# A change to a kernel

A Trainium2 kernel in Tile for eight cores. Each change is traced through the code before it is run; then its result is given, and at the end why.

## The inputs

From the reference program:

~~~python
D_MODEL = 2048
BATCH = 1
SEQ = 256
DEPTH = 2
GRID_W = 64
CTX_LEN = 256
HEAD_DIM = 128
BLOCK = 128
ROPE_THETA = 10000.0
EPS = 1e-6
NEG_INF = -1e30
A_HEADS = 8
A_KV_HEADS = 2
A_GROUP = A_HEADS // A_KV_HEADS
WINDOW = 128
A_WIDTH = A_HEADS * HEAD_DIM
A_KV = A_KV_HEADS * HEAD_DIM
B_WIDTH = 1024
HYENA_ORDER = 2
HYENA_BANDS = 16
HYENA_EMB = 1 + 2 * HYENA_BANDS
HYENA_HID = 64
SHORT_CONV = 3
DECAY_TARGET = 1e-2
DECAY_MAX = abs(math.log(DECAY_TARGET)) / 0.3
DECAY_MIN = abs(math.log(DECAY_TARGET)) / 1.5
C_HEADS = 8
C_KV_HEADS = 2
C_GROUP = C_HEADS // C_KV_HEADS
C_WIDTH = C_HEADS * HEAD_DIM
C_KV = C_KV_HEADS * HEAD_DIM
M_HEADS = 8
Q_LORA = 512
KV_LORA = 256
NOPE_DIM = 128
ROPE_DIM = 64
V_DIM = 128
QK_DIM = NOPE_DIM + ROPE_DIM
M_WIDTH = M_HEADS * V_DIM
BRANCH = A_WIDTH + B_WIDTH
EVEN_SPLIT = (A_WIDTH, A_KV, A_KV, 3 * B_WIDTH, BRANCH)
ODD_SPLIT = (C_WIDTH, C_KV, C_KV, Q_LORA, KV_LORA, ROPE_DIM, BRANCH)
EVEN_IN = sum(EVEN_SPLIT)
~~~

The reference program's inputs, by name, type and shape, before any split over the cores:

~~~text
x: bfloat16 [1, 256, 2048]
c: bfloat16 [1, 2048]
ctx: bfloat16 [1, 256, 2048]
c_ctx: bfloat16 [2048]
ada_w: bfloat16 [2, 2048, 6144]
ada_b: bfloat16 [2, 6144]
norm_g: bfloat16 [2, 2048]
w_out: bfloat16 [2, 2048, 2048]
ev_w_in: bfloat16 [1, 2048, 6656]
ev_qn_g: bfloat16 [1, 128]
ev_kn_g: bfloat16 [1, 128]
ev_sink: bfloat16 [1, 8]
ev_conv_w: bfloat16 [1, 3, 3072]
ev_conv_b: bfloat16 [1, 3072]
hy_w1: bfloat16 [1, 33, 64]
hy_b1: bfloat16 [1, 64]
hy_f1: bfloat16 [1, 64]
hy_w2: bfloat16 [1, 64, 64]
hy_b2: bfloat16 [1, 64]
hy_f2: bfloat16 [1, 64]
hy_w3: bfloat16 [1, 64, 4096]
hy_bias: bfloat16 [1, 2, 1024]
od_w_in: bfloat16 [1, 2048, 4416]
od_qn_g: bfloat16 [1, 128]
od_kn_g: bfloat16 [1, 128]
od_cq_g: bfloat16 [1, 512]
od_ckv_g: bfloat16 [1, 256]
od_wuq: bfloat16 [1, 512, 1536]
od_wukv: bfloat16 [1, 256, 2048]
od_mq_g: bfloat16 [1, 192]
od_mk_g: bfloat16 [1, 192]
~~~

## The kernel

This version passes the check below. Parts that the changes do not touch are left out, as marked.

~~~python
import math
import numpy as np
import ml_dtypes
import concourse.bass as bass
from concourse import mybir
BF = mybir.dt.bfloat16
F32 = mybir.dt.float32
FR = mybir.dt.float32r
ALU = mybir.AluOpType
ACT = mybir.ActivationFunctionType
AX = mybir.AxisListType
CB = ("core_a", "core_b", "hbm")
G8 = [list(range(8))]
EPS = 1e-6
# ... lines 15 to 22 left out
def _tables():
    t = {}
    def rope(n_rot):
        pos = np.arange(L)
        row, col = (pos // 64).astype(np.float32), (pos % 64).astype(np.float32)
        nf = n_rot // 4
        inv = (10000.0 ** (-np.arange(nf, dtype=np.float32) / nf)).astype(np.float32)
        ang = np.concatenate([row[:, None] * inv, col[:, None] * inv], -1).astype(np.float32)
        c, s = np.cos(ang).T, np.sin(ang).T
        return np.stack([np.concatenate([c, c], 0), np.concatenate([s, s], 0)], 1).astype(np.float32)
# ... lines 33 to 38 left out
    def perm(n):
# ... lines 40 to 74 left out
def kernel(tc, ins, outs):
    nc = tc.nc
    V, S, P, T, DQ = nc.vector, nc.scalar, nc.gpsimd, nc.tensor, nc.sync
    pid = nc.partition_id()
    tabs = {k: nc.inline_tensor(v, name="tab_" + k) for k, v in _tables().items()}
    ds = bass.ds
    import contextlib
    es = contextlib.ExitStack()
    with es:
        cp = es.enter_context(tc.sbuf_pool(name="cp", bufs=1))
        wp = es.enter_context(tc.sbuf_pool(name="wp", bufs=1))
# ... lines 86 to 94 left out
        up = es.enter_context(tc.psum_pool(name="up", bufs=1))
# ... lines 96 to 98 left out
        def misc(shape=(128, 512), dt=F32):
            return mp.tile(list(shape), dt, name="misc", tag="misc")
        def mm(out, lhsT, rhs, start, stop):
            T.matmul(out, lhsT, rhs, start=start, stop=stop)
        def tmp(shape, dt, tag, bufs=None):
            return phase[1].tile(list(shape), dt, name=tag, tag=tag, bufs=bufs)
        I32 = mybir.dt.int32
        def weave(*gs):
            gs = list(gs)
            while gs:
                for g in list(gs):
                    if next(g, gs) is gs:
                        gs.remove(g)
        def rsqrt_g(dst, src, scale, n, p=128, its=2):
            if scale is None:
                x = src
            else:
                x = tmp((128, n), F32, f"rsx{n}", 2)[0:p]
                yield V.tensor_scalar(x, src, scale, EPS, op0=ALU.mult, op1=ALU.add)
            i = tmp((128, n), I32, f"rsi{n}", 2)[0:p]
            yield V.tensor_scalar(i, x.bitcast(I32), 1, None, op0=ALU.logical_shift_right)
            yield V.tensor_scalar(dst.bitcast(I32), i, -1.0, float(0x5F3759DF), op0=ALU.mult, op1=ALU.add)
            V.tensor_scalar(x, x, -0.5, None, op0=ALU.mult)
            a = tmp((128, n), F32, f"rsa{n}", 2)[0:p]
            for _ in range(its):
                yield V.tensor_tensor(a, dst, x, op=ALU.mult)
                yield V.tensor_tensor(a, a, dst, op=ALU.mult)
                yield V.scalar_tensor_tensor(dst, a, 1.5, dst, op0=ALU.add, op1=ALU.mult)
        def rsqrt(*a, **k):
            weave(rsqrt_g(*a, **k))
        def gathers(items):
            with tc.collective(replica_groups=G8, shared_outs=[d for d, _ in items], sems=len(items)) as cc:
                for i, (d, s) in enumerate(items):
                    cc.remote_dma_broadcast_einops(d, s, remote_sem=cc.sems[i], repeat="R p f -> S p R f")
                for i, (d, s) in enumerate(items):
                    cc.wait_inc(cc.sems[i], 16, acquire=[d])
# ... lines 135 to 145 left out
        S.dma_start(out=hw2[:], in_=ins["hy_w2"][0])
        zf = tmp((33, 256), F32, "zf")
        S.dma_start(out=zf[:], in_=tabs["zfeat"][:, :])
        hw1 = tmp((33, 64), BF, "hw1")
        S.dma_start(out=hw1[:], in_=ins["hy_w1"][0])
# ... lines 151 to 154 left out
        DQ.dma_start(out=ident[:], in_=tabs["ident"][:, :])
# ... lines 156 to 191 left out
        def w4(name, shape=(128, 16, 128)):
            return wp.tile(list(shape), BF, name=name, tag="w4", bufs=6)
# ... lines 194 to 208 left out
        DQ.dma_start(out=hw3[:], in_=ins["hy_w3"][0].rearrange("h (o n) -> h o n", o=4)[:, :, ds(pid * 128, 128)])
        dec = tmp((128, 2, 128), F32, "dec")
        DQ.dma_start(out=dec[:], in_=tabs["decay"][:, :, ds(pid * 128, 128)])
# ... lines 212 to 220 left out
        U0 = {(c, hl): wp.tile([128, 8, 512], BF, name=f"U0{c}{hl}", tag="u0" + "abcd"[2 * c + hl]) for c in range(2) for hl in range(2)}
        wod = ins["od_w_in"][0].rearrange("(k p) n -> p k n", p=128)
        w1a = [wp.tile([128, 4, 1024], BF, name=f"w1a{i}") for i in range(2)]
        def load_w1a(i):
            if i > 1:
                w1a.append(wp.tile([128, 4, 1024], BF, name=f"w1a{i}", tag=f"ob{i - 2}"))
            DQ.dma_start(out=w1a[i][:], in_=wod[:, 4 * i:4 * i + 4, 1024:2048])
        def w0tail():
# ... lines 229 to 243 left out
            for i in (1, 0):
                R["wo0"].insert(0, w4(f"wo0{i}", (128, 8, 256)))
                DQ.dma_start(out=R["wo0"][0][:], in_=ins["w_out"][0].rearrange("(k p) n -> p k n", p=128)[:, 8 * i:8 * i + 8, :])
            load_w1a(0)
            load_w1a(1)
        R = {"wo0": []}
        dft = wp.tile([128, 2, 512], FR, name="dft", tag="dft")
        idft = wp.tile([128, 4, 256], FR, name="idft", tag="idft")
        r128x = cp.tile([128, 2, 128], F32, name="r128x")
        perm = cp.tile([128, 128], F32, name="perm")
        r128 = cp.tile([128, 2, 256], F32, name="r128")
        sink = cp.tile([128, 1], BF, name="sink")
        mask = cp.tile([128, 2, 256], BF, name="mask")
        def stat_gather(ssl, name):
# ... lines 258 to 260 left out
            V.tensor_reduce(tot[:], SG[:].rearrange("p r i -> p i r"), axis=AX.X, op=ALU.add)
            r = cp.tile([128, 4], F32, name="rst" + name)
            rsqrt(r[:], tot[:], 1.0 / 2048, 4)
            return r
        def rows_bc(r, n=4, out=None):
            pb = out if out is not None else misc((128, 512))
            for i in range(n):
# ... lines 268 to 270 left out
                V.scalar_tensor_tensor(dl[:], identb[:], r[:, i:i + 1], dh[:], op0=ALU.mult, op1=ALU.subtract)
# ... lines 272 to 275 left out
        pc = misc((128, 32), BF)
# ... lines 277 to 281 left out
        V.tensor_tensor(scb[:, 1].rearrange("p s k -> p (s k)"), cs[:], scb[:, 0].rearrange("p s k -> p (s k)"), op=ALU.subtract)
        xown = cp.tile([128, 2, 512], BF, name="xown")
        pxo = misc((128, 2, 512), BF)
# ... lines 285 to 288 left out
        pva = misc((128, 2, 8), BF)
# ... lines 290 to 293 left out
        phv = misc((64, 4), BF)
# ... lines 295 to 302 left out
        def ada(l, part):
            pa = misc((128, 2, 2, 2))
# ... lines 305 to 309 left out
            S.copy(s[:], pa[:, :, 1, :])
            for c in range(2):
                V.scalar_tensor_tensor(r[:, c, :], pa[:, c, 0, :], vaT[:, c, 3 * l + part:3 * l + part + 1], s[:, c, :], op0=ALU.add, op1=ALU.add)
            if part == 1:
                for c in range(2):
                    V.tensor_scalar(r[:, c, :], r[:, c, :], 1.0, vaT[:, c, 6 + l:7 + l], op0=ALU.add, op1=ALU.mult)
# ... lines 316 to 329 left out
        for c in range(2):
            for hl in range(2):
                us[c, hl] = tmp((128, 512), BF, f"us{c}{hl}")
            for s in range(2):
                sl = slice(s * 256, s * 256 + 256)
                S.activation(us[c, 0][:, sl], xa[:, c, sl], ACT.Identity, bias=adar[0, 0][:, c, s:s + 1])
            for s in range(2):
                sl = slice(s * 256, s * 256 + 256)
                V.scalar_tensor_tensor(us[c, 1][:, sl], xa[:, c, sl], adar[0, 0][:, c, s:s + 1], us[c, 0][:, sl], op0=ALU.add, op1=ALU.subtract)
        gathers([(U0[c, hl][:], us[c, hl][:]) for c in range(2) for hl in range(2)])
        w0tail()
        wo0 = R["wo0"]
# ... lines 342 to 346 left out
        def sin_layer(ps, bi, fi):
            a = tmp((64, 256), F32, "sina")
            V.tensor_scalar(a[:], ps, hvT[:, bi:bi + 1], hvT[:, fi:fi + 1], op0=ALU.add, op1=ALU.mult)
            n = tmp((64, 256), F32, "sinn")
            V.tensor_scalar(n[:], a[:], 1.0 / TWO_PI, MAGIC, op0=ALU.mult, op1=ALU.add)
            V.tensor_scalar(n[:], n[:], MAGIC, None, op0=ALU.subtract)
            for cc_ in (C1, C2, C3):
                V.scalar_tensor_tensor(a[:], n[:], -cc_, a[:], op0=ALU.mult, op1=ALU.add)
# ... lines 355 to 360 left out
        PIECES = [(c, hl) for c in range(2) for hl in range(2)]
        def piece(ps, nm, pi, last=3, first=0):
            c, hl = PIECES[pi]
            for R in range(8):
                mm(ps[:], W0[nm][:, 2 * R + c, :], U0[c, hl][:, R, :], pi == first and R == 0, pi == last and R == 7)
        p1 = misc((64, 256))
# ... lines 367 to 370 left out
        p2 = misc((64, 256))
# ... lines 372 to 376 left out
        V.tensor_tensor(h2h[:, 1, :], h2[:], h2h[:, 0, :], op=ALU.subtract)
        piece(pz, "z", 1)
        piece(px1, "x1", 1)
        sd = tmp((128, 2, 2, 2, 128), FR, "sd")
        hab = tmp((128, 2, 2, 2, 128), FR, "hab")
        for c in range(2):
            ph = misc((128, 4, 128))
# ... lines 384 to 386 left out
            V.tensor_tensor(hd[:].rearrange("p o d c -> p (o d) c"), ph[:], dec[:, c:c + 1, :].to_broadcast([128, 4, 128]), op=ALU.mult)
# ... lines 388 to 390 left out
            V.tensor_tensor(sd[:, c, 0], hd[:, :, 0, :], hd[:, :, 1, :], op=ALU.add)
            V.tensor_tensor(sd[:, c, 1], hd[:, :, 0, :], hd[:, :, 1, :], op=ALU.subtract)
        piece(pz, "z", 2)
        piece(px1, "x1", 2)
        pn = misc((128, 2, 2, 128))
# ... lines 396 to 398 left out
        S.copy(hn[:], pn[:])
        hin = tmp((128, 2, 128), F32, "hin")
        V.tensor_tensor(hin[:], hn[:, :, 0, :], hn[:, :, 1, :], op=ALU.add)
# ... lines 402 to 404 left out
        pvb = misc((128, 32), BF)
# ... lines 406 to 411 left out
        def conv3(ps, si, o=None):
# ... lines 413 to 415 left out
            S.activation(o[:], pv, ACT.Identity, scale=taps[1], bias=vec("cb", si))
            V.scalar_tensor_tensor(o[:, :, 1:256], pv[:, :, 0:255], taps[0], o[:, :, 1:256], op0=ALU.mult, op1=ALU.add)
            V.scalar_tensor_tensor(o[:, :, 0:255], pv[:, :, 1:256], taps[2], o[:, :, 0:255], op0=ALU.mult, op1=ALU.add)
            return o
        z = conv3(pz, 2, wp.tile([128, 2, 256], F32, name="cvz", tag="oa"))
# ... lines 421 to 425 left out
        pny = misc((128, 2, 128))
# ... lines 427 to 435 left out
        S.copy(KD[:], KA[:])
        V.tensor_tensor(KD[0:1, 0], pny[0:1], hin[0:1], op=ALU.mult)
        next_phase("p2")
        def lc_tr(zt):
            pzt = misc((128, 2, 2, 128))
# ... lines 441 to 443 left out
            zT = tmp((128, 2, 256), FR, "zT")
            S.copy(zT[:], pzt[:].rearrange("p c s n -> p c (s n)"))
            return zT
        def lc_dft(zT, order):
# ... lines 448 to 451 left out
            Y = tmp((128, 4, 2, 128), FR, "Y")
            bc = lambda K: K[:, :, order:order + 1, :].to_broadcast([128, 2, 2, 128])
# ... lines 454 to 457 left out
            V.tensor_tensor(Y[:, 0:2], m1[:], m2[:], op=ALU.subtract)
# ... lines 459 to 462 left out
            V.tensor_tensor(Y[:, 2:4], m3[:], m4[:], op=ALU.add)
            return Y
        def lc_inv(Y, zt, order, xm, zname):
            py = misc((128, 2, 256))
# ... lines 467 to 470 left out
            V.scalar_tensor_tensor(zn[:], zt[:], vec("hb", order), py[:], op0=ALU.mult, op1=ALU.add)
            V.tensor_tensor(zn[:], zn[:], xm, op=ALU.mult)
            return zn
        def tokss(ps, n, d, r_name, its=2):
            sq = tmp((128, 512), FR, "sq")
            S.activation(sq[0:d, 0:n], ps, ACT.Square)
            pss = misc((128, 4, 2))
# ... lines 478 to 480 left out
            rsqrt(r[:, 0:n // 128], pss[:, 0:n // 128, 0], 1.0 / d, n // 128, its=its)
            return r
        def gained(ps, g, n, d=128):
            o = tmp((128, 512), F32, "hq", 2)
            S.activation(o[0:d, 0:n], ps, ACT.Copy, scale=g)
            return o
        def headnorm(ps, g, n, d=128):
            r = tokss(ps, n, d, "hnr")
            o = gained(ps, g, n, d)
# ... lines 490 to 492 left out
        def rope(o, n, tab, pm, d=128):
            pr = misc((128, 512))
            mm(pr[0:d, 0:n], pm, o[0:d, 0:n], True, True)
            m = tmp((128, 256), F32, "ropem")
            V.tensor_tensor(m[0:d, 0:n], pr[0:d, 0:n], tab[:, 1, :], op=ALU.mult)
            m2 = tmp((128, 256), F32, "ropem2")
            V.tensor_tensor(m2[0:d, 0:n], o[0:d, 0:n], tab[:, 0, :], op=ALU.mult)
            V.tensor_tensor(o[0:d, 0:n], m2[0:d, 0:n], m[0:d, 0:n], op=ALU.add)
        def split(dst, src):
            S.copy(dst[0], src)
            V.tensor_tensor(dst[1], src, dst[0], op=ALU.subtract)
        def gate(ps, n=512, tag="gate"):
            th = tmp((128, n), F32, "gth")
            S.activation(th[:, 0:n], ps, ACT.Tanh, scale=0.5)
            g = tmp((128, n), F32, tag)
            V.scalar_tensor_tensor(g[:, 0:n], th[:, 0:n], 1.0, ps, op0=ALU.add, op1=ALU.mult)
            return g
# ... lines 510 to 513 left out
        Y = lc_dft(zT, 0)
# ... lines 515 to 521 left out
        Y = lc_dft(zT, 1)
        piece(pgb, "gb", 3)
        gb = gate(pgb[:], tag="gateb")
# ... lines 525 to 528 left out
        for i, (c, hl) in enumerate(PIECES):
            for R in range(8):
                mm(pkk[:], W0["k"][:, 2 * R + c, :], U0[c, hl][:, R, ds(tb * 128, 128)], i == 0 and R == 0, i == 3 and R == 7)
        sqk = tmp((128, 128), FR, "sqk")
        S.activation(sqk[:], pkk[:], ACT.Square)
        kn = gained(pkk[:], vec("ek"), 128)
        for c in range(2):
            for R in range(8):
                mm(pvo[:], U0[c, 0][:, R, ds(tb * 128, 128)], W0["v"][:, 2 * R + c, :], c == 0 and R == 0, c == 1 and R == 7)
        kvs = tmp((128, 384), BF, "kvs")
        S.copy(kvs[:, 256:384], pvo[:])
        ob = lc_inv(Y, z2, 1, xg[:], "cv0")
        obhl = [tmp((128, 512), BF, f"obhl{i}") for i in range(2)]
        split((obhl[0][:], obhl[1][:]), ob[:].rearrange("p s t -> p (s t)"))
        OB = [wp.tile([128, 8, 512], BF, name=f"OB{i}", tag=f"ob{i}") for i in range(2)]
        KVG0 = wp.tile([128, 8, 384], BF, name="KVG0", tag="oa")
        gsets = [(OB[0][:], obhl[0][:]), (OB[1][:], obhl[1][:]), (KVG0[:], kvs[:])]
        cctx = tc.collective(replica_groups=G8, shared_outs=[d for d, _ in gsets], sems=3)
        cc = cctx.__enter__()
        for i in range(2):
            cc.remote_dma_broadcast_einops(gsets[i][0], gsets[i][1], remote_sem=cc.sems[i], repeat="R p f -> S p R f")
        pssk = misc((128, 2))
        mm(pssk[:], sqk[:], ones1[:, 0:2], True, True)
        rk = tmp((128, 1), F32, "rk")
        rsqrt(rk[:], pssk[:, 0:1], 1.0 / 128, 1)
# ... lines 554 to 559 left out
        rope(kn, 128, r128x, perm[:])
        split((kvs[:, 0:128], kvs[:, 128:256]), kn[:, 0:128])
        cc.remote_dma_broadcast_einops(gsets[2][0], gsets[2][1], remote_sem=cc.sems[2], repeat="R p f -> S p R f")
        for i in range(3):
            cc.wait_inc(cc.sems[i], 16, acquire=[gsets[i][0]])
        cctx.__exit__(None, None, None)
        piece(pq, "q", 3)
        qsc = cp.tile([128, 4], F32, name="qsc")
        V.tensor_scalar(qsc[:, 0:1], vec("eq"), 128 ** -0.5, None, op0=ALU.mult)
        V.tensor_scalar(qsc[:, 1:2], vec("oq"), 128 ** -0.5, None, op0=ALU.mult)
        V.tensor_scalar(qsc[:, 2:3], vec("mqn"), 192 ** -0.5, None, op0=ALU.mult)
        V.tensor_scalar(qsc[:, 3:4], vec("mqr"), 192 ** -0.5, None, op0=ALU.mult)
# ... lines 572 to 574 left out
        qn = gained(pq[:], qsc[:, 0:1], 512)
        sqq = tmp((128, 512), FR, "sq")
        S.activation(sqq[:], pq[:], ACT.Square)
        pga = acc()
        piece(pga, "ga", 0, 2)
        rope(qn, 256, r128, perm[:])
        qhl = tmp((128, 2, 512), BF, "qhl")
        split((qhl[:, 0, :], qhl[:, 1, :]), qn[:])
        pssq = misc((128, 4, 2))
        for i in range(4):
            mm(pssq[:, i, :], sqq[:, i * 128:(i + 1) * 128], ones1[:, 0:2], True, True)
        rq0 = tmp((128, 4), F32, "rq0")
        rsqrt(rq0[:], pssq[:, :, 0], 1.0 / 128, 4)
        piece(pga, "ga", 2, 2)
        ga = gate(pga[:], tag="gatea")
        ada(0, 2)
        ada(1, 1)
        load_ada(1, 0)
        load_ada(1, 2)
        w1r = wp.tile([128, 16, 320], BF, name="w1r", tag="w1r")
# ... lines 595 to 603 stand in the diff
        khl = tmp((128, 2, 512), BF, "khl")
        v0 = tmp((128, 4, 128), BF, "v0")
        for h in range(2):
            V.tensor_copy(khl[:, h, :].rearrange("p (r t) -> p r t", r=4), KVG0[:, ds(kvh * 4, 4), h * 128:(h + 1) * 128])
        V.tensor_copy(v0[:], KVG0[:, ds(kvh * 4, 4), 256:384])
        PASS = ((0, 0), (0, 1), (1, 0))
        def sm_max(ps, nk, nr, snk=None):
            m = tmp((128, 1), F32, "sm_m", 4)
# ... lines 612 to 618 left out
        def sm_exp(ps, nk, nm, r, snk=None):
            e = tmp((128, 512), BF, "sm_e", 3)
            zs = tmp((128, 2), F32, "sm_z", 4)
            S.activation(e[:, 0:nk], ps[:, 0:nk], ACT.Exp, bias=nm[:], scale=r, accum_out=zs[:, 0:1])
            if snk is not None:
                S.activation(zs[:, 1:2], snk[:, 0:1], ACT.Exp, bias=nm[:])
            return e, zs
        def sm_diag(zs, snk=None):
            if snk is not None:
                V.tensor_tensor(zs[:, 0:1], zs[:, 0:1], zs[:, 1:2], op=ALU.add)
# ... lines 629 to 636 left out
        def av(e, dg, nk, oT, q0, vch):
            pp = misc((128, 512))
# ... lines 639 to 647 left out
        def score0(qt):
# ... lines 649 to 651 left out
            for n_, (a, b) in enumerate(PASS):
# ... lines 653 to 664 left out
        def wout0(c, ob_, w, first, last):
            for R in range(8):
                mm(pys[c][:], w[:, R, c * 128:(c + 1) * 128], ob_[:, R, :], first and R == 0, last and R == 7)
# ... lines 668 to 671 left out
        nms.append(max0(sp[1], 1))
        ez.append(exp0(sp[1], nms[1], 1))
        dg0 = sm_diag(ez[0][1], nsk)
        wout0(0, OB[0], wo0[1], True, False)
        sp.append(score0(3))
        nms.append(max0(sp[2], 2))
        ez.append(exp0(sp[2], nms[2], 2))
        av0(ez[0][0], dg0, 0)
        dg1 = sm_diag(ez[1][1], nsk)
        nms.append(max0(sp[3], 3))
        ez.append(exp0(sp[3], nms[3], 3))
# ... lines 683 to 686 left out
        V.tensor_tensor(b1[:, :, 1, :], adar[1, 0][:], b1[:, :, 0, :], op=ALU.subtract)
        B1 = cp.tile([128, 8, 2, 4], BF, name="B1")
        OA = wp.tile([128, 8, 512], BF, name="OA", tag="oa")
        cctx = tc.collective(replica_groups=G8, shared_outs=[B1[:], OA[:]], sems=2)
        cc = cctx.__enter__()
        cc.remote_dma_broadcast_einops(B1[:].rearrange("p r c x -> p r (c x)"), b1[:].rearrange("p c h s -> p (c h s)"), remote_sem=cc.sems[0], repeat="R p f -> S p R f")
# ... lines 693 to 698 left out
        oa = tmp((128, 512), BF, "oa")
        V.tensor_tensor(oa[:], po[:], ga[:], op=ALU.mult)
        cc.remote_dma_broadcast_einops(OA[:], oa[:], remote_sem=cc.sems[1], repeat="R p f -> S p R f")
        for i, d in enumerate((B1[:], OA[:])):
            cc.wait_inc(cc.sems[i], 16, acquire=[d])
        cctx.__exit__(None, None, None)
        for c in range(2):
            for s in range(2):
# ... lines 707 to 731 stand in the diff
            return w1a[k // 4][:, k % 4, off:off + w] if off < 1024 else w1r[:, k, off - 1024:off - 1024 + w]
        TOFF = [(1024, 128), (1152, 128), (512, 128), (640, 128), (768, 128), (896, 128), (0, 128), (128, 128), (1280, 64), (256, 128), (384, 128)]
        pbias = up.tile([128, 14, 4], F32, name="pbias", tag="u0")
        def bias_mm(ps, wk, w):
            for k in range(16):
# ... lines 737 to 744 stand in the diff
        ut = wp.tile([128, 8, 2, 2, 2, 32], BF, name="ut", tag="u0d")
        ul = [tmp((128, 2, 256), BF, f"ul{i}") for i in range(2)]
        Utok = wp.tile([128, 8, 256], BF, name="Utok", tag="dft")
        UG = [wp.tile([128, 8, 512], BF, name=f"UG{i}", tag="u0" + "ca"[i]) for i in range(2)]
        SG1 = cp.tile([128, 8, 4], F32, name="SG1")
        ss1 = cp.tile([128, 4], F32, name="ss1")
        cctx = tc.collective(replica_groups=G8, shared_outs=[Utok[:], SG1[:], UG[0][:], UG[1][:]], sems=4)
        cc = cctx.__enter__()
        wout0(0, OA, wo0[0], False, True)
        wout0(1, OA, wo0[0], False, True)
        SL = [slice(0, 256), slice(256, 512)]
        for c in range(2):
            for s in range(2):
                V.scalar_tensor_tensor(ha[:, c, SL[s]], pys[c][:, SL[s]], gA[:, c, s:s + 1], xA[:, c, SL[s]], op0=ALU.mult, op1=ALU.add)
            for s in range(2):
                src = ha[:, c, SL[s]].rearrange("p (S t) -> p S t", S=8)
                S.copy(ut[:, :, c, 0, s, :], src)
                V.tensor_tensor(ut[:, :, c, 1, s, :], src, ut[:, :, c, 0, s, :], op=ALU.subtract)
            if c == 1:
                cc.remote_dma_broadcast_einops(Utok[:], ut[:].rearrange("p S c h s t -> p S (c h s t)"), remote_sem=cc.sems[0], rearrange="R p S f -> S p R f")
# ... lines 765 to 772 stand in the diff
                mm(pss[:, i, :], sq1[:, c, i * 128:(i + 1) * 128], ones1[:, 0:2], c == 0, c == 1)
        V.tensor_copy(ss1[:], pss[:, :, 0])
        cc.remote_dma_broadcast_einops(SG1[:].rearrange("p r i -> p r i"), ss1[:], remote_sem=cc.sems[1], repeat="R p f -> S p R f")
        for c in range(2):
            S.copy(ul[0][:, c, :].rearrange("p (S t) -> p S t", S=8), ut[:, :, c, 0, 0, :])
            V.tensor_copy(ul[1][:, c, :].rearrange("p (S t) -> p S t", S=8), ut[:, :, c, 1, 0, :])
        for i in range(2):
            cc.remote_dma_broadcast_einops(UG[i][:], ul[i][:].rearrange("p c t -> p (c t)"), remote_sem=cc.sems[2 + i], repeat="R p f -> S p R f")
# ... lines 781 to 787 stand in the diff
        def bias_sum(a, b, p=128):
            S.copy(blo[0:p, a:b, :], pbias[0:p, a:b, 2:4])
# ... lines 790 to 799 stand in the diff
        mkv_v = KSa[:, 0:256].rearrange("p (a h t) -> p a h t", a=2, h=2)
        mq_v = KSa[:, 256:512].rearrange("p (a h t) -> p a h t", a=4, h=2)
        ks_v = KSb[:, 0:256].rearrange("p (a h t) -> p a h t", a=2, h=2)
        vs_v = KSb[:, 256:384].rearrange("p (a t) -> p a t", a=2)
        mkr_v = KSb[:, 384:512].rearrange("p (h t) -> p h t", h=2)
        UT = Utok[:].rearrange("p r (c h x) -> p r c h x", c=2, h=2)
        def tproj(ps, ti, n=64, hl=2):
            off, w = TOFF[ti]
            for h in range(hl):
                for k in range(16):
                    mm(ps, w1col(k, off, w), UT[:, k // 2, k % 2, h, 0:n], h == 0 and k == 0, h == hl - 1 and k == 15)
        pmkv, pmq = acc((128, 2, 64)), acc((128, 4, 32))
# ... lines 812 to 817 stand in the diff
        rsqrt(rst1[:], tot1[:], 1.0 / 2048, 4)
        rb1 = rows_bc(rst1, 4, out=up.tile([128, 512], F32, name="rb1", tag="u1"))
        rbS = tmp((128, 512), F32, "rbS")
        S.copy(rbS[:], rb1[:])
        rown = tmp((128, 2, 32), F32, "rown")
        for s in range(2):
            V.tensor_copy(rown[:, s, :], rbS[:, ds(pid * 32 + s * 256, 32)])
        for a in range(1, 4):
            tproj(pmq[:, a, :], 2 + a, 32)
        pk1 = acc((128, 2, 64))
        tproj(pk1[:, 0, :], 6)
        def scaled(ps, ti, na, p=128, lat=False, tag="t"):
            n = 32 if lat else 64
            t = tmp((128, na, n), F32, tag)
            r = rown[0:p, 0, :] if lat else rown[0:p].rearrange("p s t -> p (s t)")
            V.tensor_tensor(t[0:p], ps, r.unsqueeze(1).to_broadcast([p, na, n]), op=ALU.mult)
            if lat:
                V.tensor_tensor(t[0:p], t[0:p], bias[0:p, ti:ti + na, 0:1].to_broadcast([p, na, n]), op=ALU.add)
            else:
                tv = t[0:p].rearrange("p a (s t) -> p a s t", s=2)
                V.tensor_tensor(tv, tv, bias[0:p, ti:ti + na, :].unsqueeze(3).to_broadcast([p, na, 2, 32]), op=ALU.add)
            return t
        def sqr(t, p, na, n, tag):
            q = tmp((128, na, n), FR, tag)
            S.activation(q[0:p], t[0:p], ACT.Square)
            return q
        def colsum(ps, q, p, idx, n):
            for j, a in enumerate(idx):
                mm(ps, q[0:p, a, 0:n], ones1[0:p, 0:2], j == 0, j == len(idx) - 1)
        def bc64(pb, r, n):
# ... lines 848 to 850 left out
            V.scalar_tensor_tensor(dl[0:n, 0:n], identb[0:n, 0:n], r, dh[0:n, 0:n], op0=ALU.mult, op1=ALU.subtract)
            mm(pb, onesb[0:n, :], dh[0:n, 0:n], True, False)
            mm(pb, onesb[0:n, :], dl[0:n, 0:n], False, True)
        tmkv = scaled(pmkv[:], 0, 2, tag="tmkv")
        qmkv = sqr(tmkv, 128, 2, 64, "qmkv")
        tmq = scaled(pmq[:], 2, 4, lat=True, tag="tmq")
        qmq = sqr(tmq, 128, 4, 32, "qmq")
        psa = misc((64, 2, 2))
        colsum(psa[:, 0, :], qmkv, 128, range(2), 64)
        colsum(psa[0:32, 1, :], qmq, 128, range(4), 32)
        tproj(pk1[:, 1, :], 7)
        pmr = acc((128, 3, 64))
        tproj(pmr[0:64, 0, :], 8)
        xa_ = tmp((64, 2), F32, "xa_")
        V.memset(xa_[:], 1.0)
        V.tensor_scalar(xa_[:, 0:1], psa[:, 0, 0:1], 1.0 / 256, EPS, op0=ALU.mult, op1=ALU.add)
        V.tensor_scalar(xa_[0:32, 1:2], psa[0:32, 1, 0:1], 1.0 / 512, EPS, op0=ALU.mult, op1=ALU.add)
        ra = tmp((64, 2), F32, "ra")
        rsqrt(ra[:], xa_[:], None, 2, p=64)
# ... lines 870 to 921 stand in the diff
            for k in range(16):
                mm(pg1[h][:, 0:256], w1g[h][:, k, :], ugr(k, 0), k == 0, k == 15)
        gproj(0)
        V.tensor_tensor(tk[:, :, 0:32], tl[:], r128o[:, 0:1, :].to_broadcast([128, 2, 32]), op=ALU.mult)
        rm = tmp((128, 2, 32), F32, "rm")
        rm2 = tmp((64, 2, 32), F32, "rm2")
        V.tensor_tensor(rm2[:, 1, :], tmr[0:64, 0, 0:32], r64o[:, 0, :], op=ALU.mult)
        V.tensor_tensor(rm[:], prk1[:, 0:2, :], r128o[:, 1:2, :].to_broadcast([128, 2, 32]), op=ALU.mult)
        V.tensor_tensor(rm2[:, 0, :], prk1[0:64, 2, :], r64o[:, 1, :], op=ALU.mult)
        V.tensor_tensor(tk[:, :, 0:32], tk[:, :, 0:32], rm[:], op=ALU.add)
        V.tensor_tensor(tmr[0:64, 0, 0:32], rm2[:, 0, :], rm2[:, 1, :], op=ALU.add)
        split((ks_v[:, :, 0, :], ks_v[:, :, 1, :]), tk[:])
        split((mkr_v[0:64, 0, :], mkr_v[0:64, 1, :]), tmr[0:64, 0, :])
        cc.remote_dma_broadcast_einops(KVb[:], KSb[:], remote_sem=cc.sems[1], repeat="R p f -> S p R f")
# ... lines 936 to 941 stand in the diff
        def mkvg(a, h):
            o = 128 * a + 64 * h
# ... lines 944 to 965 stand in the diff
                mm(pkn[:], wukv[:, a, 0:128], mkvg(a, h), a == 0 and h == 0, a == 1 and h == 1)
        skn = tmp((128, 512), FR, "sq")
        S.activation(skn[:], pkn[:], ACT.Square)
        pqn = up.tile([128, 512], F32, name="pqn", tag="u0")
        for a in range(4):
            for h in range(2):
                mm(pqn[:, 0:256], wuq[:, a, 0:128], mqg(a, h), a == 0 and h == 0, a == 3 and h == 1)
        sqn = tmp((128, 256), FR, "sq_n")
        S.activation(sqn[:], pqn[:, 0:256], ACT.Square)
        pqr = up.tile([128, 512], F32, name="pqr", tag="u1")
        for a in range(4):
            for h in range(2):
# ... lines 978 to 983 stand in the diff
        for i in range(4):
            mm(psm[:, i, :], skn[:, i * 128:(i + 1) * 128], ones1[:, 0:2], True, True)
        for i in range(2):
            mm(psm[:, 4 + i, :], sqn[:, i * 128:(i + 1) * 128], ones1[:, 0:2], True, True)
        for i in range(2):
            mm(psm[:, 6 + i, :], sqr_[:, i * 128:(i + 1) * 128], ones1[0:64, 0:2], True, True)
        xm_ = tmp((128, 10), F32, "xm_")
        rmm = tmp((128, 10), F32, "rmm")
        kmn = wp.tile([128, 512], F32, name="kmn", tag="w1a0")
# ... lines 993 to 996 left out
        S.activation(qmr[:], pqr[0:64, 0:256], ACT.Copy, scale=qsc[0:64, 3:4])
        S.activation(kmn[:], pkn[:], ACT.Copy, scale=vec("mkn"))
        S.activation(qmnhl[:, 0, :], pqn[:, 0:256], ACT.Copy, scale=qsc[:, 2:3])
        V.tensor_scalar(xm_[:, 0:6], psm[:, 0:6, 0], 1.0 / 128, EPS, op0=ALU.mult, op1=ALU.add)
        V.tensor_scalar(xm_[:, 6:8], psm[:, 6:8, 0], 1.0 / 64, EPS, op0=ALU.mult, op1=ALU.add)
        V.tensor_scalar(xm_[:, 8:10], psm[:, 8:10, 0], 1.0 / 128, EPS, op0=ALU.mult, op1=ALU.add)
        nr = tmp((128, 4), F32, "nr")
        def fill_q():
            yield V.scalar_tensor_tensor(qmnhl[:, 1, :], pqn[:, 0:256], qsc[:, 2:3], qmnhl[:, 0, :], op0=ALU.mult, op1=ALU.subtract)
            pr = misc((128, 512))
            mm(pr[0:64, 0:256], perm64[:], qmr[:], True, True)
            m2 = tmp((128, 256), F32, "ropem2")
            yield V.tensor_tensor(m2[0:64], qmr[:], r64[:, 0, :], op=ALU.mult)
            m = tmp((128, 256), F32, "ropem")
            yield V.tensor_tensor(m[0:64], pr[0:64, 0:256], r64[:, 1, :], op=ALU.mult)
            yield V.tensor_tensor(qmr[:], m2[0:64], m[0:64], op=ALU.add)
        weave(rsqrt_g(rmm[:], xm_[:], None, 10), fill_q())
        rr = tmp((128, 2), F32, "rr")
        V.scalar_tensor_tensor(rr[:], xm_[:, 4:6], -2.0, rmm[:, 4:6], op0=ALU.mult, op1=ALU.mult)
# ... lines 1016 to 1021 stand in the diff
        KG = KVb[:, :, 0:256].rearrange("p r (a f) -> p r a f", a=2)
        V.tensor_copy(k1[:].rearrange("p h r t -> p r h t"), KG[:, :, ds(kvh, 1), :].rearrange("p r o (h t) -> p r (o h) t", h=2))
        v1T = tmp((128, 8, 64), BF, "v1T")
        VG = KVb[:, :, 256:384].rearrange("p r (a t) -> p r a t", a=2)
        S.copy(v1T[:], VG[:, :, ds(kvh, 1), :].rearrange("p r o t -> p r (o t)"))
        mkvh = wp.tile([128, 2, 512], BF, name="mkvh", tag="ob1")
        for a in range(2):
            S.copy(mkvh[:, a, :].rearrange("p (r t) -> p r t", r=8), mkvg(a, 0))
        def score_c(qt):
            qs = slice(qt * 128, (qt + 1) * 128)
            ps = acc()
            for n_, (a, b) in enumerate(PASS):
                mm(ps[:], q1hl[:, a, qs], k1[:, b].rearrange("p r t -> p (r t)"), n_ == 0, n_ == 2)
            return ps
        def score_m(qt):
            qs = slice(qt * 128, (qt + 1) * 128)
            ps = up.tile([128, 512], F32, name="psm", tag=f"u{qt}")
            for n_, (a, b) in enumerate(PASS):
                mm(ps[:], qmnhl[:, a, qs], kmnhl[:, b, :], n_ == 0, False)
            for n_, (a, b) in enumerate(PASS):
# ... lines 1042 to 1047 left out
        split((kmnhl[:, 0, :], kmnhl[:, 1, :]), kmn[:])
        split((qmrhl[:, 0, :], qmrhl[:, 1, :]), qmr[:])
        sc.append(score_c(1))
        nmc = [sm_max(sc[0], 512, nr[:, 0:1])]
        ezc = [sm_exp(sc[0], 512, nmc[0], rmm[:, 8:9])]
        pvv = misc((128, 4, 128), BF)
        for c in range(4):
            T.transpose(pvv[:, c, :], v1T[:, 2 * c:2 * c + 2, :].rearrange("p r t -> p (r t)"), identb[:])
        v1 = tmp((128, 4, 128), BF, "v1")
        S.copy(v1[:], pvv[:])
        sm_ = [score_m(0)]
        nmc.append(sm_max(sc[1], 512, nr[:, 1:2]))
        ezc.append(sm_exp(sc[1], 512, nmc[1], rmm[:, 9:10]))
        sm_.append(score_m(1))
# ... lines 1062 to 1067 stand in the diff
        ezm.append(sm_exp(sm_[1], 512, nmm[1], rmm[:, 5:6]))
        po1 = acc()
        av(ezc[0][0], dgc[0], 512, po1, 0, lambda c: v1[:, c, :])
        pvm = acc((128, 4, 128))
        for c in range(4):
            for a in range(2):
                mm(pvm[:, c, :], mkvh[:, a, c * 128:(c + 1) * 128], wukv[:, a, 128:256], a == 0, a == 1)
        vm = tmp((128, 4, 128), BF, "vm")
        S.copy(vm[:], pvm[:])
        dgm = [sm_diag(ezm[0][1])]
        av(ezc[1][0], dgc[1], 512, po1, 128, lambda c: v1[:, c, :])
        dgm.append(sm_diag(ezm[1][1]))
        o1 = [tmp((128, 256), BF, f"o1{i}") for i in range(2)]
        OG = [wp.tile([128, 8, 256], BF, name=f"OG{i}", tag=("oa", "idft")[i]) for i in range(2)]
        cctx = tc.collective(replica_groups=G8, shared_outs=[OG[0][:], OG[1][:]], sems=2)
        cc = cctx.__enter__()
        V.tensor_tensor(o1[0][:], po1[:, 0:256], g1[0][:, 0:256], op=ALU.mult)
        cc.remote_dma_broadcast_einops(OG[0][:], o1[0][:], remote_sem=cc.sems[0], repeat="R p f -> S p R f")
# ... lines 1086 to 1088 left out
        V.tensor_tensor(o1[1][:], po2[:, 0:256], g1[1][:, 0:256], op=ALU.mult)
        cc.remote_dma_broadcast_einops(OG[1][:], o1[1][:], remote_sem=cc.sems[1], repeat="R p f -> S p R f")
        for i in range(2):
            cc.wait_inc(cc.sems[i], 16, acquire=[OG[i][:]])
        cctx.__exit__(None, None, None)
        h1r = wp.tile([128, 2, 256], F32, name="h1r", tag="w1r")
        phr = misc((128, 2, 256))
# ... lines 1096 to 1098 left out
        S.copy(h1r[:], phr[:])
        pg = misc((128, 256))
# ... lines 1101 to 1105 left out
        S.copy(grow[:], pg[:])
        fo = [tmp((128, 256), BF, f"fo{a}") for a in range(2)]
        pf = [acc(), acc()]
        for a in range(2):
            for R in range(8):
                mm(pf[a][:, 0:256], OG[0][:, R, a * 128:(a + 1) * 128], wo1[0][:, R, :], R == 0, False)
        for a in range(2):
            for R in range(8):
                mm(pf[a][:, 0:256], OG[1][:, R, a * 128:(a + 1) * 128], wo1[1][:, R, :], False, R == 7)
            ft = tmp((128, 256), F32, "ft", 2)
            V.tensor_tensor(ft[:], pf[a][:, 0:256], grow[:], op=ALU.mult)
            V.tensor_tensor(fo[a][:], ft[:], h1r[:, a, :], op=ALU.add)
        FO = [wp.tile([128, 8, 256], BF, name=f"FO{a}", tag="u0" + "ca"[a]) for a in range(2)]
        gathers([(FO[a][:], fo[a][:]) for a in range(2)])
        for a in range(2):
            DQ.dma_start(out=outs[0][0, a * 128:(a + 1) * 128, :].rearrange("p (r n) -> p r n", r=8), in_=FO[a][:])
        man.__exit__(None, None, None)
        next_phase(None)
~~~

## The check

Each version is built for the chip and then run in the instruction-level simulator with its race detector on. The run must end, and the outputs must be finite and agree with the reference within bounds. A version can fail by a data race, a semaphore race, a deadlock, NaN or inf, wrong values, a read of memory that it has not written, or a refusal by the build. The simulator fills memory that was never written with NaN and refuses most reads of bytes that still belong to an earlier tile. Tile gives a tile its slot at its first write; tiles of one tag take their slots in the order in which the code first writes them, while other ready work may be reordered; a deadlock over slots is found when the kernel is built.

## Change 1, to the kernel above

~~~diff
--- before.py
+++ after.py
@@ -595,9 +595,6 @@
         DQ.dma_start(out=w1r[:], in_=wod[:, :, 2048:2368])
         w1q = w4("w1q")
         DQ.dma_start(out=w1q[:], in_=wod[:, :, ds(pid * 128, 128)])
-        w1g = [w4(f"w1g{h}") for h in range(2)]
-        for h in range(2):
-            DQ.dma_start(out=w1g[h][:], in_=wod[:, :, ds(pid * 128 + 2368 + 1024 * h, 128)])
         gA = cp.tile([128, 2, 2], F32, name="gA")
         V.tensor_tensor(gA[:], adar[0, 2][:], adar[1, 1][:], op=ALU.mult)
         xA = wp.tile([128, 2, 512], F32, name="xA", tag="u0b")
@@ -707,25 +704,14 @@
                 sl = slice(s * 256, s * 256 + 256)
                 S.activation(xA[:, c, sl], xown[:, c, sl], ACT.Copy, scale=adar[1, 1][:, c, s:s + 1])
         wout0(1, OB[1], wo0[1], False, False)
+        load_w1a(2)
+        load_w1a(3)
+        w1g = [w4(f"w1g{h}") for h in range(2)]
+        def load_w1g(h):
+            DQ.dma_start(out=w1g[h][:], in_=wod[:, :, ds(pid * 128 + 2368 + 1024 * h, 128)])
         wo1 = [w4(f"wo1{i}", (128, 8, 256)) for i in range(2)]
         def load_wo1(i):
             DQ.dma_start(out=wo1[i][:], in_=ins["w_out"][1].rearrange("(k p) n -> p k n", p=128)[:, 8 * i:8 * i + 8, :])
-        for i in (2, 3):
-            w1a.append(wp.tile([128, 4, 1024], BF, name=f"w1a{i}", tag=f"ob{i - 2}"))
-            V.tensor_copy(w1a[i][0:1, 0, 0:2], OA[0:1, 0, 0:2])
-            DQ.dma_start(out=w1a[i][:], in_=wod[:, 4 * i:4 * i + 4, 1024:2048])
-        wuq = wp.tile([128, 4, 192], BF, name="wuq")
-        DQ.dma_start(out=wuq[:], in_=ins["od_wuq"][0].rearrange("(k p) n -> p k n", p=128))
-        wukv = wp.tile([128, 2, 256], BF, name="wukv")
-        DQ.dma_start(out=wukv[:], in_=ins["od_wukv"][0].rearrange("(k p) n -> p k n", p=128))
-        perm64 = cp.tile([64, 64], F32, name="perm64")
-        DQ.dma_start(out=perm64[:], in_=tabs["perm64"][:, :])
-        r128o = cp.tile([128, 2, 32], F32, name="r128o")
-        DQ.dma_start(out=r128o[:], in_=tabs["rope128"][:, :, ds(pid * 32, 32)])
-        r64o = cp.tile([64, 2, 32], F32, name="r64o")
-        DQ.dma_start(out=r64o[:], in_=tabs["rope64"][:, :, ds(pid * 32, 32)])
-        r64 = cp.tile([64, 2, 256], F32, name="r64")
-        DQ.dma_start(out=r64[:], in_=tabs["rope64"][:, :, :])
         ada(1, 2)
         next_phase("p3")
         def w1col(k, off, w):
@@ -737,8 +723,7 @@
                 mm(ps, wk(k), B1[:, k // 2, k % 2, :], k == 0, k == 15)
         for i in (0, 1, 8):
             bias_mm(pbias[0:TOFF[i][1], i, :], lambda k: w1col(k, *TOFF[i]), TOFF[i][1])
-        for i, w in enumerate((w1q, w1g[0], w1g[1])):
-            bias_mm(pbias[:, 11 + i, :], lambda k: w[:, k, :], 128)
+        bias_mm(pbias[:, 11, :], lambda k: w1q[:, k, :], 128)
         hs = wp.tile([128, 2, 512], F32, name="hs", tag="ada", bufs=2)
         sq1 = wp.tile([128, 2, 512], FR, name="sq1", tag="idft")
         ha = wp.tile([128, 2, 512], F32, name="ha", tag="ada", bufs=2)
@@ -765,8 +750,6 @@
             for s in range(2):
                 V.scalar_tensor_tensor(hs[:, c, SL[s]], pys[c][:, SL[s]], adar[0, 2][:, c, s:s + 1], xown[:, c, SL[s]], op0=ALU.mult, op1=ALU.add)
                 S.activation(sq1[:, c, SL[s]], hs[:, c, SL[s]], ACT.Square)
-        for i in range(2, 5):
-            bias_mm(pbias[0:TOFF[i][1], i, :], lambda k: w1col(k, *TOFF[i]), TOFF[i][1])
         pss = misc((128, 4, 2))
         for i in range(4):
             for c in range(2):
@@ -781,7 +764,7 @@
         for i, d in enumerate((Utok[:], SG1[:], UG[0][:], UG[1][:])):
             cc.wait_inc(cc.sems[i], 16, acquire=[d])
         cctx.__exit__(None, None, None)
-        for i in (5, 6, 7, 9, 10):
+        for i in (2, 3, 4, 5, 6, 7, 9, 10):
             bias_mm(pbias[0:TOFF[i][1], i, :], lambda k: w1col(k, *TOFF[i]), TOFF[i][1])
         bias = tmp((128, 14, 2), F32, "bias")
         blo = tmp((128, 14, 2), F32, "blo")
@@ -790,10 +773,7 @@
             V.tensor_tensor(bias[0:p, a:b, :], pbias[0:p, a:b, 0:2], blo[0:p, a:b, :], op=ALU.add)
         bias_sum(0, 8)
         bias_sum(8, 9, 64)
-        bias_sum(9, 14)
-        for i in range(2):
-            V.tensor_copy(wo1[i][0:1, 0, 0:2], UG[1][0:1, 0, 0:2])
-            load_wo1(i)
+        bias_sum(9, 12)
         KSa = tmp((128, 512), BF, "KSa")
         KSb = tmp((128, 512), BF, "KSb")
         V.memset(KSb[64:128, 384:512], 0.0)
@@ -812,6 +792,23 @@
         for a in range(2):
             tproj(pmkv[:, a, :], a)
         tproj(pmq[:, 0, :], 2, 32)
+        V.tensor_copy(w1g[0][0:1, 0, 0:2], UT[0:1, 0, 0, 0, 0:2])
+        load_w1g(0)
+        wuq = wp.tile([128, 4, 192], BF, name="wuq")
+        DQ.dma_start(out=wuq[:], in_=ins["od_wuq"][0].rearrange("(k p) n -> p k n", p=128))
+        wukv = wp.tile([128, 2, 256], BF, name="wukv")
+        DQ.dma_start(out=wukv[:], in_=ins["od_wukv"][0].rearrange("(k p) n -> p k n", p=128))
+        perm64 = cp.tile([64, 64], F32, name="perm64")
+        DQ.dma_start(out=perm64[:], in_=tabs["perm64"][:, :])
+        r128o = cp.tile([128, 2, 32], F32, name="r128o")
+        DQ.dma_start(out=r128o[:], in_=tabs["rope128"][:, :, ds(pid * 32, 32)])
+        r64o = cp.tile([64, 2, 32], F32, name="r64o")
+        DQ.dma_start(out=r64o[:], in_=tabs["rope64"][:, :, ds(pid * 32, 32)])
+        r64 = cp.tile([64, 2, 256], F32, name="r64")
+        DQ.dma_start(out=r64[:], in_=tabs["rope64"][:, :, :])
+        load_w1g(1)
+        load_wo1(0)
+        load_wo1(1)
         tot1 = cp.tile([128, 4], F32, name="tot1")
         V.tensor_reduce(tot1[:], SG1[:].rearrange("p r i -> p i r"), axis=AX.X, op=ALU.add)
         rst1 = cp.tile([128, 4], F32, name="rst1")
@@ -870,52 +867,59 @@
         pba = misc((128, 96))
         bc64(pba[:, 0:64], ra[:, 0:1], 64)
         bc64(pba[:, 64:96], ra[0:32, 1:2], 32)
+        for a in range(2):
+            tproj(pmr[:, 1 + a, :], 9 + a, hl=1)
         tk = scaled(pk1[:], 6, 2, tag="tk")
         qk = sqr(tk, 128, 2, 64, "qk")
+        tmr = scaled(pmr[0:64, 0:1, :], 8, 1, p=64, tag="tmr")
+        qmr_ = sqr(tmr, 64, 1, 64, "qmr_")
+        psb = misc((64, 3, 2))
+        for a in range(2):
+            colsum(psb[:, a, :], qk, 128, [a], 64)
+        colsum(psb[:, 2, :], qmr_, 64, [0], 64)
         for a in range(2):
             V.scalar_tensor_tensor(tmkv[:, a, :], tmkv[:, a, :], vec("ckv", a), pba[:, 0:64], op0=ALU.mult, op1=ALU.mult)
         S.copy(mkv_v[:, :, 0, :], tmkv[:])
         for a in range(4):
             V.scalar_tensor_tensor(tmq[:, a, :], tmq[:, a, :], vec("cq", a), pba[:, 64:96], op0=ALU.mult, op1=ALU.mult)
         S.copy(mq_v[:, :, 0, :], tmq[:])
-        V.tensor_tensor(mkv_v[:, :, 1, :], tmkv[:], mkv_v[:, :, 0, :], op=ALU.subtract)
-        V.tensor_tensor(mq_v[:, :, 1, :], tmq[:], mq_v[:, :, 0, :], op=ALU.subtract)
+        xb_ = tmp((64, 3), F32, "xb_")
+        V.tensor_scalar(xb_[:, 0:2], psb[:, 0:2, 0], 1.0 / 128, EPS, op0=ALU.mult, op1=ALU.add)
+        V.tensor_scalar(xb_[:, 2:3], psb[:, 2, 0:1], 1.0 / 64, EPS, op0=ALU.mult, op1=ALU.add)
+        rbb = tmp((64, 3), F32, "rbb")
         KVa = wp.tile([128, 8, 512], BF, name="KVa", tag="u0b")
         KVb = wp.tile([128, 8, 512], BF, name="KVb", tag="u0d")
         cctx = tc.collective(replica_groups=G8, shared_outs=[KVa[:], KVb[:]], sems=2)
         cc = cctx.__enter__()
-        cc.remote_dma_broadcast_einops(KVa[:], KSa[:], remote_sem=cc.sems[0], repeat="R p f -> S p R f")
-        tmr = scaled(pmr[0:64, 0:1, :], 8, 1, p=64, tag="tmr")
-        qmr_ = sqr(tmr, 64, 1, 64, "qmr_")
-        for a in range(2):
-            tproj(pmr[:, 1 + a, :], 9 + a, hl=1)
-        psb = misc((64, 3, 2))
-        for a in range(2):
-            colsum(psb[:, a, :], qk, 128, [a], 64)
-        colsum(psb[:, 2, :], qmr_, 64, [0], 64)
+        def fill_a():
+            yield V.tensor_tensor(mkv_v[:, :, 1, :], tmkv[:], mkv_v[:, :, 0, :], op=ALU.subtract)
+            V.tensor_tensor(mq_v[:, :, 1, :], tmq[:], mq_v[:, :, 0, :], op=ALU.subtract)
+            yield cc.remote_dma_broadcast_einops(KVa[:], KSa[:], remote_sem=cc.sems[0], repeat="R p f -> S p R f")
+            tv_ = tmp((128, 2, 64), F32, "tv")
+            yield V.tensor_tensor(tv_[:], pmr[:, 1:3, :], rown[:].rearrange("p s t -> p (s t)").unsqueeze(1).to_broadcast([128, 2, 64]), op=ALU.mult)
+            yield
+            yield V.tensor_tensor(vs_v[:].rearrange("p a (s t) -> p a s t", s=2), tv_[:].rearrange("p a (s t) -> p a s t", s=2), bias[:, 9:11, :].unsqueeze(3).to_broadcast([128, 2, 2, 32]), op=ALU.add)
+        weave(fill_a(), rsqrt_g(rbb[:], xb_[:], None, 3, p=64))
         ugr = lambda k, h: UG[h][:, k // 2, (k % 2) * 256:(k % 2) * 256 + 256]
         pq1 = acc()
         for k in range(16):
             mm(pq1[:, 0:256], w1q[:, k, :], ugr(k, 0), k == 0, False)
-        xb_ = tmp((64, 3), F32, "xb_")
-        V.tensor_scalar(xb_[:, 0:2], psb[:, 0:2, 0], 1.0 / 128, EPS, op0=ALU.mult, op1=ALU.add)
-        V.tensor_scalar(xb_[:, 2:3], psb[:, 2, 0:1], 1.0 / 64, EPS, op0=ALU.mult, op1=ALU.add)
-        rbb = tmp((64, 3), F32, "rbb")
-        rsqrt(rbb[:], xb_[:], None, 3, p=64)
         pbb = misc((128, 3, 64))
         for a in range(3):
             bc64(pbb[:, a, :], rbb[:, a:a + 1], 64)
-        for k in range(16):
-            mm(pq1[:, 0:256], w1q[:, k, :], ugr(k, 1), False, k == 15)
-        tv_ = scaled(pmr[:, 1:3, :], 9, 2, tag="tv")
-        S.copy(vs_v[:], tv_[:])
         V.scalar_tensor_tensor(tk[:], tk[:], vec("ok"), pbb[:, 0:2, :], op0=ALU.mult, op1=ALU.mult)
         V.scalar_tensor_tensor(tmr[0:64], tmr[0:64], vec("mkr", 0, 64), pbb[0:64, 2:3, :], op0=ALU.mult, op1=ALU.mult)
         tl = tmp((128, 2, 32), F32, "tl")
         V.tensor_copy(tl[:], tk[:, :, 0:32])
+        for k in range(8):
+            mm(pq1[:, 0:256], w1q[:, k, :], ugr(k, 1), False, False)
         prk1 = misc((128, 3, 32))
         mm(prk1[:, 0:2, :], perm[:], tl[:], True, True)
         mm(prk1[0:64, 2, :], perm64[:], tmr[0:64, 0, 0:32], True, True)
+        for k in range(8, 16):
+            mm(pq1[:, 0:256], w1q[:, k, :], ugr(k, 1), False, k == 15)
+        for i in range(2):
+            bias_mm(pbias[:, 12 + i, :], lambda k: w1g[i][:, k, :], 128)
         pg1 = [None, None]
         def gproj(h):
             pg1[h] = acc()
@@ -936,6 +940,7 @@
         for i, d in enumerate((KVa[:], KVb[:])):
             cc.wait_inc(cc.sems[i], 16, acquire=[d])
         cctx.__exit__(None, None, None)
+        bias_sum(12, 14)
         def mqg(a, h):
             o = 256 + 64 * a + 32 * h
             return KVa[:, :, o:o + 32]
@@ -944,22 +949,6 @@
             return KVa[:, :, o:o + 64]
         def krg(h):
             return KVb[0:64, :, 384 + 64 * h:448 + 64 * h]
-        tq = tmp((128, 256), F32, "tq")
-        V.tensor_tensor(tq[:], pq1[:, 0:256], rbS[:, 0:256], op=ALU.mult)
-        V.tensor_scalar(tq[:], tq[:], bias[:, 11, 0:1], None, op0=ALU.add)
-        q1 = gained(tq[:], qsc[:, 1:2], 256)
-        sq_q = tmp((128, 256), FR, "sq_q")
-        S.activation(sq_q[:], tq[:], ACT.Square)
-        gproj(1)
-        def ggate(h):
-            t = tmp((128, 256), F32, "tg", 2)
-            V.tensor_tensor(t[:], pg1[h][:, 0:256], rbS[:, 0:256], op=ALU.mult)
-            V.tensor_scalar(t[:], t[:], bias[:, 12 + h, 0:1], None, op0=ALU.add)
-            return gate(t[:], 256, tag=f"gate1{h}")
-        g1 = [ggate(0), None]
-        rope(q1, 256, r128, perm[:])
-        q1hl = tmp((128, 2, 256), BF, "q1hl")
-        split((q1hl[:, 0, :], q1hl[:, 1, :]), q1[:, 0:256])
         pkn = acc()
         for a in range(2):
             for h in range(2):
@@ -978,6 +967,21 @@
                 mm(pqr[0:64, 0:256], wuq[:, a, 128:192], mqg(a, h), a == 0 and h == 0, a == 3 and h == 1)
         sqr_ = tmp((64, 256), FR, "sq_r")
         S.activation(sqr_[:], pqr[0:64, 0:256], ACT.Square)
+        tq = tmp((128, 256), F32, "tq")
+        V.tensor_tensor(tq[:], pq1[:, 0:256], rbS[:, 0:256], op=ALU.mult)
+        V.tensor_scalar(tq[:], tq[:], bias[:, 11, 0:1], None, op0=ALU.add)
+        q1 = gained(tq[:], qsc[:, 1:2], 256)
+        sq_q = tmp((128, 256), FR, "sq_q")
+        S.activation(sq_q[:], tq[:], ACT.Square)
+        def ggate(h):
+            t = tmp((128, 256), F32, "tg", 2)
+            V.tensor_tensor(t[:], pg1[h][:, 0:256], rbS[:, 0:256], op=ALU.mult)
+            V.tensor_scalar(t[:], t[:], bias[:, 12 + h, 0:1], None, op0=ALU.add)
+            return gate(t[:], 256, tag=f"gate1{h}")
+        g1 = [None, None]
+        rope(q1, 256, r128, perm[:])
+        q1hl = tmp((128, 2, 256), BF, "q1hl")
+        split((q1hl[:, 0, :], q1hl[:, 1, :]), q1[:, 0:256])
         psm = misc((128, 10, 2))
         for i in range(2):
             mm(psm[:, 8 + i, :], sq_q[:, i * 128:(i + 1) * 128], ones1[:, 0:2], True, True)
@@ -1016,6 +1020,7 @@
         V.tensor_scalar(nr[:, 0:2], rmm[:, 8:10], -1.0, None, op0=ALU.mult)
         V.tensor_tensor(rr[:], rr[:], rmm[:, 6:8], op=ALU.mult)
         V.tensor_scalar(nr[:, 2:4], rmm[:, 4:6], -1.0, None, op0=ALU.mult)
+        gproj(1)
         pkb = rows_bc(rmm[:, 0:4], 4, out=up.tile([128, 512], F32, name="pkb", tag="u0"))
         pqb = rows_bc(rr[:], 2, out=up.tile([128, 512], F32, name="pqb", tag="u1"))
         k1 = wp.tile([128, 2, 8, 64], BF, name="k1", tag="ob0")
@@ -1062,6 +1067,7 @@
         dgc = [sm_diag(ezc[0][1])]
         nmm = [sm_max(sm_[0], 512, nr[:, 2:3])]
         ezm = [sm_exp(sm_[0], 512, nmm[0], rmm[:, 4:5])]
+        g1[0] = ggate(0)
         g1[1] = ggate(1)
         dgc.append(sm_diag(ezc[1][1]))
         nmm.append(sm_max(sm_[1], 512, nr[:, 3:4]))
~~~

### Trace

1. Hunks in order.
 - H1: removes the early creation and DMA of `w1g` (tag `w4`, six slots).
 - H2: calls `load_w1a(2)`, `load_w1a(3)` (tags `ob0`, `ob1`) without the one-element copy from `OA`. It creates the `w1g` objects and removes the loads of `wuq`, `wukv`, `perm64`, `r128o`, `r64o`, `r64`.
 - H3 to H5: `pbias` (PSUM tag `u0`) columns 12, 13 leave the early group; columns 2 to 4 move behind the `Utok` collective.
 - H6: `bias_sum(9, 14)` becomes `bias_sum(9, 12)`; the `wo1` touches and loads go.
 - H7: after `tproj(pmq[:, 0, :], 2, 32)`: a touch of `w1g[0]`, then loads of `w1g`, the small tables and `wo1`.
 - H8: reorders `pmr`, `psb`, `KSa`; adds `fill_a` woven with `rsqrt_g`; splits the second `pq1` pass 8 + 8; adds `bias_mm` for 12, 13.
 - H9: `bias_sum(12, 14)` after the KV waits.
 - H10, H11: `tq`, `q1`, `rope`, `q1hl` move behind `pqr`.
 - H12, H13: `gproj(1)` after the `rmm` weave; both `ggate` calls after `ezm[0]`.

2. `w1a[2]`, `w1a[3]`. The list holds indices 0 and 1, so `load_w1a(2)` appends index 2 with tag `ob0` and `load_w1a(3)` index 3 with `ob1`; columns `1024:2048` and k blocks 8 to 11 and 12 to 15 match the removed lines. Could the DMA overwrite `OB` while it is in use? `OB` was filled by peers and all of it was waited for by `cc.wait_inc(cc.sems[i], 16, ...)`. Its printed last reader is `wout0(1, OB[1], wo0[1], False, False)`, directly before. The tag makes the new first write wait for the old tile's release. The removed copy from `OA` only delayed the DMA; `OA` is another buffer, so no data ordering went with it.

3. `w4` slots. First-write order at the end is `wo0[1]`, `wo0[0]`, `w1q`, `w1g[0]`, `w1g[1]`, `wo1[0]`, `wo1[1]`. That is seven tiles over six slots. Does the seventh hang? With `wo0` both held, `wo1[0]` is the sixth. `wo1[1]` needs one release; `wo0[1]` was last read at the `OB[1]` product and `wo0[0]` at `wout0(1, OA, wo0[0], False, True)`, both before the `Utok` wait. Neither waits for a late load. The code creates `w1g` before `wo1` and first writes them in that same order, so tag order agrees with first use.

4. The touch: `V.tensor_copy(w1g[0][0:1, 0, 0:2], UT[0:1, 0, 0, 0, 0:2])`. `UT` has dims p r c h x, so the source is [1, 2], as is the destination, both bf16 in SBUF with one input. `Utok` has been waited for. `load_w1g(0)` then rewrites the whole tile, a tracked write-after-write, so the two junk elements do not survive. `w1g[1]` gets its first write from its DMA over all of [128, 16, 128].

5. Moved tables: who reads before the load? `perm64` is first read by `mm(prk1[0:64, 2, :], perm64[:], ...)`; `r128o` and `r64o` after `gproj(0)`; `wukv` at `pkn`; `wuq` at `pqn`; `r64` in `fill_q`; `wo1` at `pf`. All lie after H7. The tags and sizes are as before, so no pool grows.

6. `pbias`. Columns: 0, 1, 8, 11 early; 2 to 7, 9, 10 after the collective; 12, 13 in H8. Sums: `bias_sum(0, 8)`, `(8, 9, 64)`, `(9, 12)`, `(12, 14)`. Every column is computed once and before its sum. Does the start flag of column 12 spoil others? The Trainium skill's PSUM page says `first_mm` clears bits over the bank and quadrants, never data, so only unfinished groups suffer. Each `bias_mm` runs k = 0 to 15 on PE without another group in that bank; the sums of 0 to 11 are tracked reads before the new writes.

 Is tag `u0` taken meanwhile? `rb1` uses `u1`; the next `u0` tile is `pqn`, created after `bias_sum(12, 14)`. So `pbias` is still live at its last read, and its release does not depend on `pqn`.

7. `pmr` and `psb`. Column 0 of `pmr` is finished before `tproj(pmr[:, 1 + a, :], 9 + a, hl=1)`; for hl=1 the start is at h=0,k=0 and the stop at h=0,k=15. The later starts clear bits but leave column 0's data, so `scaled(pmr[0:64, 0:1, :], ...)` reads right values; Tile serialises the bank. `psb` is now written while `pba` still has readers. Does that hang with few misc slots? `pba`'s readers need `tmkv`, `tmq`, `vec` only, none needs `psb`, so a wait of `psb` ends. The misc count is left out, but no cycle exists for any.

8. `weave(fill_a(), rsqrt_g(...))` by hand. Trip 1: the `mkv_v` low half, then the shift on `xb_`. Trip 2: the `mq_v` low half and the send of `KVa`, then the magic subtraction. Trip 3: `tv_`, then the -0.5 scaling and first product. Trip 4: bare yield. Trip 5: the `vs_v` add. Then `fill_a` ends, and `rsqrt_g` finishes its six iteration steps alone. Yielded values are not the list `gs`, so no generator is dropped early.

 Is `KSa` complete at the send? The high halves come from `S.copy`, the lows from the two subtractions: 2·2·64 + 4·2·32 = 512 columns. All are written first in code, and the dependency is tracked. `cc` exists before `weave` runs.

 `tv_` is PSUM [128,2,64] times `rown` from SBUF, one PSUM input, legal on VectorE. The add views 64 as 2 × 32 and takes `bias[:, 9:11, :]`, summed in `bias_sum(9, 12)`. The result goes to bf16 SBUF, the value `scaled` and `S.copy` made. `xb_` is filled in columns 0:2 and 2:3 before the weave, so `rbb` sees no unwritten bytes.

9. KV collective. `KSb` gets `vs_v` here, `ks_v` and `mkr_v` later, and its [64:128, 384:512] zeros from the kept memset; the send on `cc.sems[1]` follows. Two sends, two semaphores, two waits of 16, unchanged. Nothing moved inside the collective waits for `KVa` or `KVb`: `bias_mm` 12, 13 needs `w1g` and `B1`.

10. `pq1`. Pass h=0 has k 0 to 15 with start only at k=0; pass h=1 runs k 0 to 7 with stop False, then `prk1`, then 8 to 15 with stop at 15. `prk1` is another misc tile, and two live tiles never share a bank, so its start does not clear `pq1`'s bits. The sum has the same 32 terms.

11. acc slots; their count is left out. First-write order is `pq1`, `pg1[0]`, `pkn`, `pg1[1]`, `sc[0]`, `sc[1]`, then `po1`. Could the late gates close a cycle? `pg1[0]` is held until `ggate(0)`, which needs `rbS` and `bias` only. `pq1` is freed by `tq`, needing the same; `pkn` by `skn`, `kmn`. `sc[0]` may wait on any of these, but no `ggate` input depends on a score. `po1` comes after both gates. The sequence is satisfiable even with a small pool. Inside `ggate`, tags `tg` (two slots) and `gth` are written in order, and `g1[0]` exists before `o1[0]`.

12. `gproj(1)` now reads `UG[0]` and `w1g[1]` after the `rmm` weave. Printed reuse of `u0c` is `FO[0]`, at the end. The tags in lines 993 to 996 are left out; a reuse there would wait for the release, and `gproj(1)` needs none of those tiles. `kmn` on `w1a0`, `k1` on `ob0` and `mkvh` on `ob1` follow the last `tproj` and `bias_mm` reads of `w1a`.

13. `q1` block. `pq1`, `rbS`, `bias[:, 11]` are ready; `sq_q` precedes `psm`; `q1hl` precedes `score_c`. `rope`'s misc tile comes before `psm`, and its `ropem` tiles end before `fill_q` creates the next ones in code order.

14. Weighing: no read precedes its write, no bank group is broken, no slot order contradicts its releases. The riskiest new access is the late write of `pbias` columns 12, 13, closed by `bias_sum(12, 14)` standing before `pqn` takes `u0`. What remains uncertain is the unseen slot counts and the left-out tags. The forecast is a pass.

Verdict before the run: it passes the check (chance of passing: 87 in 100).

### Result

The version passed the check.

## Why change 1 passed

A near version deadlocked:

~~~text
concourse.bass_interp.DeadlockException: Deadlock detected!
Tile pqn_2162 (needed by I-2163, InstMatmult from kernel.py::102) is waiting for a slot of tag 'u0' of pool 'up' (bufs=1); all of that tag's slots are held by pbias_1277.
If the tiles on a line above must be live at the same time, raise bufs= for their tag or give some of them another tag.
Core 0, ins I-2164, InstMatmult from kernel.py::102 deadlocked waiting for instruction I-2163, InstMatmult from kernel.py::102 to start in instruction I-2164
Core 0, ins I-2165, InstMatmult from kernel.py::102 deadlocked waiting for instruction I-2164, InstMatmult from kernel.py::102 to start in instruction I-2165
[cut]
~~~

From that version to this one:

~~~diff
--- before.py
+++ after.py
@@ -941,4 +941,5 @@
             cc.wait_inc(cc.sems[i], 16, acquire=[d])
         cctx.__exit__(None, None, None)
+        bias_sum(12, 14)
         def mqg(a, h):
             o = 256 + 64 * a + 32 * h
@@ -980,5 +981,4 @@
         g1 = [None, None]
         rope(q1, 256, r128, perm[:])
-        bias_sum(12, 14)
         q1hl = tmp((128, 2, 256), BF, "q1hl")
         split((q1hl[:, 0, :], q1hl[:, 1, :]), q1[:, 0:256])
~~~

The place that could most easily have broken is PSUM tag `u0` of pool `up`, which has `bufs=1`. `pbias` holds that only slot, and `pqn = up.tile([128, 512], F32, name="pqn", tag="u0")` needs it next.

The change computes columns 12 and 13 of `pbias` late, by `bias_mm(pbias[:, 12 + i, :], ...)`, and their only reader is `bias_sum(12, 14)`. In the passing version that call stands after the KV collective's `cctx.__exit__` and before the `pqn` matmuls, so every access to `pbias` precedes the first write of `pqn` in code order and the slot can be released.

In the near version the call stood after `rope(q1, 256, r128, perm[:])`, behind the `pqn` and `pqr` matmuls. `pqn` then waited for `pbias`, while the last reads of `pbias` came after work that needed `pqn`. The message names the wait, and the diff shows the late reads: `pqn_2162` waits for tag `u0` (bufs=1), held by `pbias_1277`, and later matmuls wait behind I-2163 to start.

The rule, that a one-slot tag must not have its old tile's last access come, on an engine whose order `tc.manual_schedule` fixes, after work that needs the next tile, comes from the code and the message. Tile found it while building, so nothing reaches a chip.

The trace in hindsight. The forecast was right. Step 6 decided it: it found `pqn` as the next `u0` tile, "created after `bias_sum(12, 14)`", and step 14 named that line again. The near version's deadlock confirms that this placement is the deciding one.

The ground of the forecast holds, but some sentences of the trace do not. Step 7 ("no cycle exists for any"), step 11 ("satisfiable even with a small pool") and step 12, on the left-out tags, all argue that a wait for a slot ends if the old tile's readers need nothing from the new tile. The near version refutes that argument: `bias_sum(12, 14)` needs nothing from `pqn`, yet standing behind `pqn` in the code it deadlocked.

Two smaller slips change nothing. The copy from `OA` that step 1 calls one-element moves two elements, `0:2`. In step 8 only the last three of the six iteration steps of `rsqrt_g` run alone, since the first three run in trips 3 to 5.

Steps 2, 7, 11 and 12 rested partly on left-out lines: the readers of `OB`, the misc and acc slot counts, the tags of left-out tiles. The pass settles those doubts for this build and simulator run. Recounted: 512 columns of `KSa`, seven `w4` tiles over six slots and 32 `pq1` terms all hold.

To carry over. When a change delays part of the writes to a tile in a one-slot PSUM tag, check that the tile's last read still stands in the code before the first write of the next tile with that tag.
